# A change to a kernel

A Trainium2 kernel in raw Bass for eight cores. Each change is traced through the code before it is run; then its result is given, and at the end why.

## The reference

~~~python
import math
import jax
import jax.numpy as jnp
from jax import lax
import numpy as np
D_MODEL = 1024
BATCH = 16
SEQ = 2048
DEPTH = 1
DEC_BATCH = 4
DEC_SEQ = 4096
PAST_LEN = 128
D_FF = 2816
CHUNK = 128
A_WIDTH = 512
A_GROUPS = 8
A_GROUP_DIM = A_WIDTH // A_GROUPS
B_HEADS = 4
HEAD_DIM = 64
B_QK = B_HEADS * 2 * HEAD_DIM
B_V = B_HEADS * 2 * HEAD_DIM
Q_BLOCK = 128
N_BUCKETS = 32
MAX_DISTANCE = 128
IN_COLS = 2 * A_WIDTH + 2 * B_QK + B_V + 2 * D_MODEL
EPS = 1e-6
kernel_name = "hybrid_sgu_diffattn_macaron_encoder"
def rms_norm(x, g):
    xf = x.astype(jnp.float32)
    y = xf * lax.rsqrt(jnp.mean(xf * xf, axis=-1, keepdims=True) + EPS)
    return (y * g.astype(jnp.float32)).astype(x.dtype)
def swiglu_ffn(x, w_in, w_out):
    gate, up = jnp.split(x @ w_in, 2, axis=-1)
    return (jax.nn.silu(gate) * up) @ w_out
def rel_position_bucket(rel):
    half = N_BUCKETS // 2
    max_exact = half // 2
    bucket = jnp.where(rel > 0, half, 0).astype(jnp.int32)
    n = jnp.abs(rel)
    nf = jnp.maximum(n, 1).astype(jnp.float32)
    large = max_exact + (jnp.log(nf / max_exact) / math.log(MAX_DISTANCE / max_exact)
                         * (half - max_exact)).astype(jnp.int32)
    large = jnp.minimum(large, half - 1)
    return bucket + jnp.where(n < max_exact, n, large)
def spatial_gating(u, v, norm_g, w_s, b_s):
    B, S, _ = v.shape
    vc = rms_norm(v, norm_g).reshape(B, S // CHUNK, CHUNK, A_GROUPS, A_GROUP_DIM)
    s = jnp.einsum('gts,bcsgd->bctgd', w_s, vc) + b_s.T[None, None, :, :, None]
    return u * s.reshape(B, S, A_WIDTH)
def diff_attention(q, k, v, lam, rel_bias):
    B, S, H, _, dh = q.shape
    nq = S // Q_BLOCK
    qb = jnp.moveaxis(q.reshape(B, nq, Q_BLOCK, H, 2, dh), 1, 0)
    kpos = jnp.arange(S, dtype=jnp.int32)
    def one_block(args):
        qblk, start = args
        logits = jnp.einsum('bqhcd,bkhcd->bhcqk', qblk, k,
                            preferred_element_type=jnp.float32)
        qpos = start + jnp.arange(Q_BLOCK, dtype=jnp.int32)
        bias = rel_bias[rel_position_bucket(kpos[None, :] - qpos[:, None])].astype(jnp.float32)
        logits = logits + jnp.transpose(bias, (2, 0, 1))[None, :, None]
        p = jax.nn.softmax(logits, axis=-1)
        w = p[:, :, 0] - lam * p[:, :, 1]
        return jnp.einsum('bhqk,bkhe->bqhe', w.astype(v.dtype), v)
    starts = jnp.arange(nq, dtype=jnp.int32) * Q_BLOCK
    out = lax.map(one_block, (qb, starts))
    return jnp.moveaxis(out, 0, 1).reshape(B, S, H, 2 * dh)
def encoder_layer(x, layer_idx, rel_bias, ffn1_norm, ffn1_w_in, ffn1_w_out, mix_norm, w_in,
                  gate_bias, sgu_norm, sgu_w, sgu_b, q_norm, k_norm, lambda_q1, lambda_k1,
                  lambda_q2, lambda_k2, diff_subln, w_proj_a, w_proj_b, w_out,
                  ffn2_norm, ffn2_w_in, ffn2_w_out, final_norm):
    B, S, _ = x.shape
    x = x + 0.5 * swiglu_ffn(rms_norm(x, ffn1_norm), ffn1_w_in, ffn1_w_out)
    h = rms_norm(x, mix_norm)
    proj = h @ w_in
    c0 = 2 * A_WIDTH
    c1 = c0 + B_QK
    c2 = c1 + B_QK
    c3 = c2 + B_V
    uv, q, k, v, g = jnp.split(proj, [c0, c1, c2, c3], axis=-1)
    u, va = jnp.split(jax.nn.gelu(uv), 2, axis=-1)
    a_out = spatial_gating(u, va, sgu_norm, sgu_w, sgu_b)
    q = rms_norm(q.reshape(B, S, B_HEADS, 2, HEAD_DIM), q_norm) * (HEAD_DIM ** -0.5)
    k = rms_norm(k.reshape(B, S, B_HEADS, 2, HEAD_DIM), k_norm)
    v = v.reshape(B, S, B_HEADS, 2 * HEAD_DIM)
    lambda_init = 0.8 - 0.6 * math.exp(-0.3 * layer_idx)
    lam = (jnp.exp(jnp.sum(lambda_q1.astype(jnp.float32) * lambda_k1.astype(jnp.float32)))
           - jnp.exp(jnp.sum(lambda_q2.astype(jnp.float32) * lambda_k2.astype(jnp.float32)))
           + lambda_init)
    b_out = diff_attention(q, k, v, lam, rel_bias)
    b_out = (rms_norm(b_out, diff_subln) * (1.0 - lambda_init)).reshape(B, S, B_V)
    gates = jax.nn.sigmoid((g + gate_bias).astype(jnp.float32)).astype(x.dtype)
    g_a, g_b = jnp.split(gates, 2, axis=-1)
    merged = g_a * (a_out @ w_proj_a) + g_b * (b_out @ w_proj_b)
    x = x + merged @ w_out
    x = x + 0.5 * swiglu_ffn(rms_norm(x, ffn2_norm), ffn2_w_in, ffn2_w_out)
    return rms_norm(x, final_norm)
def setup_inputs(seed: int = 0) -> dict:
    key = jax.random.key(seed)
    ks = iter(jax.random.split(key, 40))
    nrm = lambda shape, s: jax.random.normal(next(ks), shape, jnp.float32) * s
    gain = lambda shape: 1.0 + nrm(shape, 0.01)
    L = DEPTH
    return {
        "x_prompt": nrm((BATCH, SEQ, D_MODEL), 1.0),
        "x_sample": nrm((DEC_BATCH, DEC_SEQ, D_MODEL), 1.0),
        "rel_bias": nrm((N_BUCKETS, B_HEADS), 0.5),
        "ffn1_norm": gain((L, D_MODEL)),
        "ffn1_w_in": nrm((L, D_MODEL, 2 * D_FF), D_MODEL ** -0.5),
        "ffn1_w_out": nrm((L, D_FF, D_MODEL), D_FF ** -0.5),
        "mix_norm": gain((L, D_MODEL)),
        "w_in": nrm((L, D_MODEL, IN_COLS), D_MODEL ** -0.5),
        "gate_bias": nrm((L, 2 * D_MODEL), 0.02),
        "sgu_norm": gain((L, A_WIDTH)),
        "sgu_w": nrm((L, A_GROUPS, CHUNK, CHUNK), CHUNK ** -0.5),
        "sgu_b": 1.0 + nrm((L, A_GROUPS, CHUNK), 0.02),
        "q_norm": gain((L, HEAD_DIM)),
        "k_norm": gain((L, HEAD_DIM)),
        "lambda_q1": nrm((L, HEAD_DIM), 0.1),
        "lambda_k1": nrm((L, HEAD_DIM), 0.1),
        "lambda_q2": nrm((L, HEAD_DIM), 0.1),
        "lambda_k2": nrm((L, HEAD_DIM), 0.1),
        "diff_subln": gain((L, 2 * HEAD_DIM)),
        "w_proj_a": nrm((L, A_WIDTH, D_MODEL), A_WIDTH ** -0.5),
        "w_proj_b": nrm((L, B_V, D_MODEL), B_V ** -0.5),
        "w_out": nrm((L, D_MODEL, D_MODEL), D_MODEL ** -0.5),
        "ffn2_norm": gain((L, D_MODEL)),
        "ffn2_w_in": nrm((L, D_MODEL, 2 * D_FF), D_MODEL ** -0.5),
        "ffn2_w_out": nrm((L, D_FF, D_MODEL), D_FF ** -0.5),
        "final_norm": gain((L, D_MODEL)),
    }
def reference(x_prompt, x_sample, rel_bias, ffn1_norm, ffn1_w_in, ffn1_w_out, mix_norm, w_in,
              gate_bias, sgu_norm, sgu_w, sgu_b, q_norm, k_norm, lambda_q1, lambda_k1,
              lambda_q2, lambda_k2, diff_subln, w_proj_a, w_proj_b, w_out,
              ffn2_norm, ffn2_w_in, ffn2_w_out, final_norm):
    y_prompt = x_prompt
    y_sample = x_sample
    for l in range(DEPTH):
        layer_params = (ffn1_norm[l], ffn1_w_in[l], ffn1_w_out[l], mix_norm[l], w_in[l],
                        gate_bias[l], sgu_norm[l], sgu_w[l], sgu_b[l], q_norm[l], k_norm[l],
                        lambda_q1[l], lambda_k1[l], lambda_q2[l], lambda_k2[l], diff_subln[l],
                        w_proj_a[l], w_proj_b[l], w_out[l], ffn2_norm[l], ffn2_w_in[l],
                        ffn2_w_out[l], final_norm[l])
        y_prompt = encoder_layer(y_prompt, l, rel_bias, *layer_params)
        y_sample = encoder_layer(y_sample, l, rel_bias, *layer_params)
    return (y_prompt, y_sample)
~~~

## The kernel

This version passes the check below. Parts that the changes do not touch are left out, as marked.

~~~python
import math
import numpy as np
import concourse.bass as bass
import concourse.mybir as mybir
from concourse.bass_utils import run_bass_kernel_spmd
from contextlib import ExitStack
F32 = mybir.dt.float32
BF16 = mybir.dt.bfloat16
AF = mybir.ActivationFunctionType
ALU = mybir.AluOpType
AX = mybir.AxisListType
D = 1024
DFF = 2816
EPS = 1e-6
GELU_A = math.sqrt(0.044715)
GELU_C = math.sqrt(2.0 / math.pi)
LAMBDA_INIT = 0.8 - 0.6 * math.exp(0.0)
NTOK = 6144
ARENA_BYTES = 210944
MASK = -30000.0
class Op:
    __slots__ = ("eng", "fn", "deps", "is_dma", "ch", "ch_idx", "signaled", "tick")
    def __init__(self, eng, fn, is_dma=False, ch=None):
        self.eng = eng
        self.fn = fn
        self.deps = []
        self.is_dma = is_dma
        self.ch = ch
        self.ch_idx = 0
        self.signaled = False
        self.tick = 0
class Prog:
    ENGS = ["pe", "act", "dve", "pool", "sp"]
    def __init__(self, nc):
        self.nc = nc
        self.ops = {e: [] for e in self.ENGS}
        self.last_w = {}
        self.readers = {}
        self.ch_ops = {}
        self.extent = {}
        self.alias = {}
        self.touched = {}
    def place(self, name, lo, hi):
        assert name not in self.extent, name
        self.alias[name] = []
        for other, (a, b) in self.extent.items():
            if a < hi and lo < b:
                self.alias[name].append(other)
                self.alias[other].append(name)
        self.extent[name] = (lo, hi)
    def add(self, eng, fn, reads=(), writes=(), dma_ch=None):
# ... lines 52 to 97 left out
    def emit(self, stack):
        nc = self.nc
        esem = {}
        for e in self.ENGS:
            if e == "sp":
                continue
            esem[e] = stack.enter_context(nc.semaphore("S_" + e))
        chsem = {}
        for i, ch in enumerate(self.ch_ops):
            chsem[ch] = stack.enter_context(nc.semaphore("D%d" % i))
# ... lines 108 to 142 left out
        def _(eng):
            run("pe", eng)
        @block.scalar
        def _(eng):
            run("act", eng)
        @block.vector
        def _(eng):
            run("dve", eng)
        @block.gpsimd
        def _(eng):
            run("pool", eng)
        @block.sync
        def _(eng):
            run("sp", eng)
class Ring:
    def __init__(self, bufs, seq, fill):
        self.seq = seq
        self.fill = fill
        self.loaded = 0
        self.used = 0
        self.where = []
        for i in bufs:
            self._issue(i)
    def _issue(self, buf):
        if self.loaded < len(self.seq):
            self.fill(buf, self.seq[self.loaded])
            self.where.append(buf)
            self.loaded += 1
    def get(self, piece):
        assert self.seq[self.used] == piece, (self.seq[self.used], piece)
        buf = self.where[self.used]
        self.used += 1
        return buf
    def release(self, buf):
        self._issue(buf)
class Recorder:
    def __init__(self):
        self.seq = []
    def get(self, piece):
        self.seq.append(piece)
        return 0
    def release(self, buf):
        pass
class Task:
    __slots__ = ("w", "fn", "deps", "at")
    def __init__(self, w, fn, deps):
        self.w = w
        self.fn = fn
        self.deps = list(deps)
        self.at = None
    def ready(self, now):
        return all(d.at is not None and (lag is None or d.at + lag <= now) for d, lag in self.deps)
class Clock:
    def __init__(self):
        self.now = 0.0
class Filler:
    def __init__(self, tasks, steps, clock, step_us, least_us):
        self.tasks = list(tasks)
        self.total = sum(t.w for t in tasks)
        self.steps = steps
        self.done = 0.0
        self.clock = clock
        self.step_us = step_us
        self.least_us = least_us
# ... lines 207 to 246 left out
def build_program():
    nc = bass.Bass("TRN2", target_bir_lowering=False)
    st = ExitStack()
    H = {}
# ... lines 251 to 259 left out
    ]:
        H[name] = nc.dram_tensor(name, list(shape), F32, kind="ExternalInput")
    y = nc.dram_tensor("y", [NTOK, D], F32, kind="ExternalOutput")
    x1d = nc.dram_tensor("x1d", [NTOK, D], F32)
    x2d = nc.dram_tensor("x2d", [NTOK, D], F32)
    hTd = nc.dram_tensor("hTd", [12, 128, 4096], BF16)
    gscr = nc.dram_tensor("gscr", [4, 128, 512], F32)
    wscr = nc.dram_tensor("wscr", [37, 128, 4096], BF16)
    def bc(h, n, off=0):
        return bass.AP(h, off, [[0, 128], [1, n]])
    with st:
        P = Prog(nc)
        arena = st.enter_context(nc.sbuf_tensor("arena", [128, ARENA_BYTES // 2], BF16))
        PS = [st.enter_context(nc.psum_tensor("ps%d" % i, [128, 1024], F32)) for i in range(4)]
        class Alloc:
            def __init__(self, base, limit=ARENA_BYTES):
                self.off = base
                self.limit = limit
            def __call__(self, name, dtype, shape):
# ... lines 279 to 288 left out
                if dtype == F32:
                    a = a.bitcast(F32)
                if len(shape) == 2:
                    a = a.rearrange("p (a b) -> p a b", a=shape[0])
                elif len(shape) == 3:
                    a = a.rearrange("p (a b c) -> p a b c", a=shape[0], b=shape[1])
                return a
        dry = [False]
        def A(*args, **kw):
            if not dry[0]:
                P.add(*args, **kw)
        def psbank(i):
            return PS[i // 2][:, (i % 2) * 512:(i % 2) * 512 + 512]
        def psbank_bf(i):
            return psbank(i).bitcast(BF16)
# ... lines 304 to 309 left out
        gk = fx("gk", F32, [1])
        gbias = fx("gbias", F32, [16])
        bsT = fx("bsT", F32, [8])
        wsT = fx("wsT", BF16, [8, 128])
        nlam = fx("nlam", F32, [1])
        cpos = fx("cpos", F32, [4])
        cneg = fx("cneg", F32, [4])
        cposm = fx("cposm", F32, [4])
        cnegm = fx("cnegm", F32, [4])
        parc = fx("parc", F32, [1])
        mhalf = fx("mhalf", F32, [8])
        strips = {}
        for side in ("neg", "pos"):
            for part in ("hi", "lo"):
                strips[(side, part)] = fx("strip_" + side + part, BF16, [4, 384])
        f_ss = fx("f_ss", F32, [8])
        f_rs = fx("f_rs", F32, [8])
        RBASE = fx.off
        TBASE = 96544
        fv = Alloc(RBASE)
        wout = fv("wout", BF16, [22, D])
        f_xb = [fv("f_xb%d" % i, F32, [D]) for i in range(3)]
        f_xn = [fv("f_xn%d" % i, BF16, [D]) for i in range(2)]
        xnT = [fv("xnT0", BF16, [8, 1024])]
        fwin = [fv("fwin%d" % i, BF16, [4096]) for i in range(2)]
        f_junk = fv("f_junk", BF16, [D])
        assert fv.off <= RBASE + TBASE
        fv.off = RBASE + TBASE
        xnT.append(fv("xnT1", BF16, [8, 1024]))
        fwin.append(fv("fwin2", BF16, [4096]))
        f_sg = [fv("f_sg%d" % i, F32, [512]) for i in range(2)]
        actT_lo = fv("actTlo", BF16, [11, 1024])
        late_off = fv.off
        actT_hi = fv("actThi", BF16, [11, 1024])
        f_xr = [fv("f_xr%d" % i, F32, [D]) for i in range(3)]
        hst_off = fv.off
        hst = fv("hst", BF16, [8, 512])
        gfin = Alloc(hst_off)("gfin", F32, [D])
        def act_of(slot):
            return (actT_lo, actT_hi)[slot // 11][:, slot % 11, :]
        def act_name(slot):
            return ("actTlo", "actThi")[slot // 11]
        tv = Alloc(RBASE)
        KT = tv("KT", BF16, [4, 4096])
        V = tv("V", BF16, [32, 4, 129])
        wvb_off = tv.off
        QT = [tv("QT%d" % i, BF16, [4, 512]) for i in range(2)]
        wvb = Alloc(wvb_off)("wvb", BF16, [4096])
        QS = [tv("QS%d" % i, BF16, [4, 512]) for i in range(2)]
        PT = [tv("PT%d" % i, BF16, [1024]) for i in range(3)]
        o_sb = tv("o_sb", F32, [2, 4, 129])
        t_o = tv("t_o", F32, [4, 128])
        t_osq = tv("t_osq", F32, [4, 128])
        assert tv.off == RBASE + TBASE
        thT = [tv("thT%d" % i, BF16, [8, 512]) for i in range(2)]
        wp = [tv("wp0", BF16, [4096])]
        hb0_off = tv.off
        obn = tv("obn", BF16, [4, 512])
        boT = tv("boT", BF16, [4, 512])
        assert tv.off == hb0_off + 8192
        hb0 = Alloc(hb0_off)("hb0", BF16, [8, 512])
        AT = [tv("AT%d" % i, BF16, [4, 512]) for i in range(3)]
        wp += [tv("wp%d" % i, BF16, [4096]) for i in range(1, 3)]
        t_r8 = tv("t_r8", F32, [8])
        t_os = tv("t_os", F32, [8])
        late_pre = tv.off
        t_xg = [tv("t_xg%d" % i, F32, [D]) for i in range(2)]
        t_sw = tv("t_sw", F32, [D])
        t_vn = tv("t_vn", BF16, [512])
        t_s1 = tv("t_s1", F32, [512])
        t_A = [tv("t_A%d" % i, BF16, [512]) for i in range(2)]
        t_vs = tv("t_vs", F32, [4])
        t_k8 = [tv("t_k8%d" % i, F32, [8]) for i in range(4)]
        early_pre = tv.off
        t_raw = [tv("t_raw%d" % i, F32, [512]) for i in range(3)]
        t_sq = [tv("t_sq%d" % i, F32, [512]) for i in range(2)]
        t_qn = [tv("t_qn%d" % i, BF16, [512]) for i in range(2)]
        t_qs = [tv("t_qs%d" % i, BF16, [512]) for i in range(2)]
        pv = Alloc(late_pre)
        t_xh = [pv("t_xh%d" % i, F32, [D]) for i in range(2)]
        pv = Alloc(early_pre)
        t_ta = [pv("t_ta%d" % i, F32, [512]) for i in range(2)]
        t_tb = [pv("t_tb%d" % i, F32, [512]) for i in range(2)]
        mT = pv("mT", BF16, [8, 512])
        tmp = Alloc(late_off)
        s_rb = tmp("s_rb", F32, [4])
        s_rbB = tmp("s_rbB", F32, [4, 128])
        s_oh = tmp("s_oh", F32, [512])
# ... lines 398 to 409 left out
        def load_gcol(i, nm):
            A("sp", lambda e: e.dma_start(
                out=gcol[:, i, :], in_=H[nm].ap().rearrange("o (k p) -> p (o k)", p=128),
                allow_slow_non_contiguous=True), writes=[("gcol", i)], dma_ch=("gcol", i))
        load_gcol(0, "ffn1_norm")
        conv = []
        def conv_dma(piece, dst, src):
            i = len(conv)
            def go():
                A("pool", lambda e: e.dma_start(out=dst, in_=src), writes=[("wscr", piece, i)], dma_ch=("cv", i % 6))
                conv_of.setdefault(piece, []).append(("wscr", piece, i))
            conv.append(go)
        conv_of = {}
        Q_P, U_P, VA_P, WK_P, WV_P, OC_P, WO_P = 22, 23, 24, 25, 26, 27, 35
        def conv_ffn(h, base):
            win = h.ap().rearrange("(k p) c -> p k c", p=128)
            for pc in range(11):
                d = wscr.ap()[base + pc].rearrange("p (k c) -> p k c", k=8)
                conv_dma(base + pc, d[:, :, 0:256], win[:, :, pc * 256:(pc + 1) * 256])
                conv_dma(base + pc, d[:, :, 256:512], win[:, :, DFF + pc * 256:DFF + (pc + 1) * 256])
# ... lines 430 to 451 left out
        def convert(n):
            for _ in range(n):
                if conv_next[0] < len(conv):
                    conv[conv_next[0]]()
                    conv_next[0] += 1
        def wload(bufs, nm):
            def fill(i, piece):
                n = 3072 if OC_P <= piece < WO_P else 4096
                A("sp", lambda e: e.dma_start(out=bufs[i][:, 0:n], in_=wscr.ap()[piece][:, 0:n]), reads=list(conv_of[piece]),
                  writes=[nm + str(i)], dma_ch=(nm, i))
            return fill
        nblk = [0]
        def rows(t, b):
            return t.ap()[b * 128:(b + 1) * 128, :]
        def rms_of(src, src_res, n, scale, junk, junk_res, ss, rs, key):
            A("dve", lambda e: e.memset(ss, 0.0), writes=[key])
            A("act", lambda e: e.activation(out=junk, in_=src, func=AF.Square, scale=scale, accum_out=ss),
              reads=[src_res, key], writes=[key, junk_res])
            A("pool", lambda e: e.tensor_scalar(out=ss, in0=ss, scalar1=EPS, scalar2=None, op0=ALU.add),
              reads=[key], writes=[key])
            A("pool", lambda e: e.tensor_tensor(out=rs, in0=ss, in1=mhalf[:, 0:1], op=ALU.pow),
              reads=[key, "mhalf"], writes=[key])
# ... lines 474 to 480 left out
            def scale():
                xn = f_xn[i % 2]
                A("act", lambda e: e.mul(out=xn, in_=src, mul=rs), reads=[src_res, key], writes=["f_xn%d" % (i % 2)])
# ... lines 484 to 488 left out
        def norm_b(i, gi, dst, dst_res):
            xn = f_xn[i % 2]
            bank = 6 + (i % 2)
            for k in range(8):
                A("pe", lambda e, k=k: e.transpose(out=psbank_bf(bank)[:, k * 128:(k + 1) * 128],
                                                   in_=xn[:, k * 128:(k + 1) * 128], identity=idb),
                  reads=["f_xn%d" % (i % 2), "idb"], writes=[("ps", bank)])
            A("dve", lambda e: e.tensor_tensor(
                out=dst, in0=psbank_bf(bank).rearrange("p (k t) -> p k t", k=8),
                in1=gcol[:, gi, :].unsqueeze(2).to_broadcast([128, 8, 128]), op=ALU.mult),
              reads=[("ps", bank), ("gcol", gi)], writes=[dst_res])
        xbn = [0]
        def x_load(src, b):
            i = xbn[0] % 3
            xbn[0] += 1
            A("sp", lambda e: e.dma_start(out=f_xb[i], in_=rows(src, b)),
              reads=[("x2", b)] if src is x2d else [], writes=["f_xb%d" % i], dma_ch=("xb", i))
            return i
        def ffn_stage(second, src, w_in_h, w_out_h, gi, base):
            wo_v = w_out_h.ap().rearrange("(k p) c -> p k c", p=128)
            def wout_load(q, n):
                A("pool", lambda e: e.dma_start(out=wout[:, 2 * q:2 * (q + n), :], in_=wo_v[:, 2 * q:2 * (q + n), :]),
                  writes=[("wout", i) for i in range(q, q + n)], dma_ch=("wout", q))
# ... lines 512 to 514 left out
            def fill(i, piece):
                if not direct[0]:
                    from_scratch(i, piece)
                    return
                direct[0] -= 1
                pc = piece - base
                w = fwin[i].rearrange("p (k c) -> p k c", k=8)
                for x in range(2):
                    A("pool", lambda e, x=x: e.dma_start(out=w[:, :, x * 256:(x + 1) * 256],
                                                         in_=win_v[:, :, x * DFF + pc * 256:x * DFF + (pc + 1) * 256]),
                      writes=["fwin%d" % i] if x == 0 else [("fwin%d" % i, 1)], dma_ch=("fwd", i, x))
            def keep(i, piece):
                A("sp", lambda e: e.dma_start(out=wscr.ap()[piece], in_=fwin[i]), reads=["fwin%d" % i, ("fwin%d" % i, 1)],
                  writes=[("wscr", piece, 0)], dma_ch=("fws", i))
                conv_of[piece] = [("wscr", piece, 0)]
# ... lines 530 to 535 left out
            def res_load(b):
                i = xrn[0] % 3
                xrn[0] += 1
                xr_of[b] = i
                A("sp", lambda e: e.dma_start(out=f_xr[i], in_=rows(src, b)),
                  reads=[("x2", b)] if second else [], writes=["f_xr%d" % i], dma_ch=("xr", i))
            def nload(b):
                loads[b] = x_load(src, b)
            def na(b, later=None):
                state[b] = norm_a(f_xb[loads[b]], "f_xb%d" % loads[b], later)
            def nb(b):
                c, j = b // 8, b % 8
                norm_b(state[b], gi, xnT[c % 2][:, :, j * 128:(j + 1) * 128], ("xnT%d" % (c % 2), j))
            def h_b(b, i):
                j = b % 4
                norm_b(i, 1, hst[:, :, j * 128:(j + 1) * 128], ("hst", j))
                if j == 3:
                    A("sp", lambda e: e.dma_start(out=hTd.ap()[b // 4], in_=hst.rearrange("p k t -> p (k t)")),
                      reads=[("hst", jj) for jj in range(4)], writes=[("hTd", b // 4)], dma_ch="hst")
# ... lines 555 to 579 left out
                    def do_na(b=b):
                        na(b)
                        if b + 3 < 8:
                            nload(b + 3)
# ... lines 584 to 689 left out
        def fbank():
            fbn[0] += 1
            return banks[0][fbn[0] % len(banks[0])]
        def proj_mm(bank, hT, hres, j, w, wres):
            for k in range(8):
                A("pe", lambda e, k=k: e.matmul(out=psbank(bank), lhsT=hT[:, k, j * 128:(j + 1) * 128], rhs=w[:, k, :],
                                                start=(k == 0), stop=(k == 7)), reads=[hres, wres], writes=[("ps", bank)])
        rawn = [0]
        tpn = [0]
        def chain(stages, first=()):
            out = []
            for k, (w, fn, lag) in enumerate(stages):
                out.append(Task(w, fn, [(out[-1], lag)] if k else list(first)))
            return out
        def qk_chain(get, j, dsts, dst_res, gcolq, gres, swap, first=()):
# ... lines 705 to 709 left out
            def s0():
                hT, hres, w, wres = get()
                b = fbank()
                proj_mm(b, hT, hres, j, w, wres)
                A("dve", lambda e: e.tensor_copy(out=raw, in_=psbank(b)), reads=[("ps", b)], writes=[rres])
            def s0b():
                A("act", lambda e: e.activation(out=sq, in_=raw, func=AF.Square), reads=[rres], writes=[sres])
            def s1():
                A("dve", lambda e: e.reduce_sum(out=k8, in_=sq.rearrange("p (g d) -> p g d", g=8), axis=AX.X), reads=[sres],
                  writes=[kres])
                A("pool", lambda e: e.tensor_scalar(out=k8, in0=k8, scalar1=1.0 / 64, scalar2=EPS, op0=ALU.mult, op1=ALU.add),
                  reads=[kres], writes=[kres])
                A("pool", lambda e: e.tensor_tensor(out=k8, in0=k8, in1=mhalf, op=ALU.pow), reads=[kres, "mhalf"],
                  writes=[kres])
# ... lines 724 to 741 left out
            def s3():
                b = fbank()
                srcs = [(qn, nres)] + ([(qs, nsres)] if swap == "both" else [])
                for x, (src, res) in enumerate(srcs):
                    for h in range(4):
                        A("pe", lambda e, x=x, h=h, src=src: e.transpose(
                            out=psbank_bf(b)[:, x * 512 + h * 128:x * 512 + (h + 1) * 128],
                            in_=src[:, h * 128:(h + 1) * 128], identity=idb), reads=[res, "idb"], writes=[("ps", b)])
                for x, (dst, res) in enumerate(zip(dsts, dst_res)):
                    A("dve", lambda e, x=x, dst=dst: e.tensor_scalar(
                        out=dst, in0=psbank_bf(b)[:, x * 512:(x + 1) * 512].rearrange("p (h t) -> p h t", h=4),
                        scalar1=gcolq, scalar2=None, op0=ALU.mult), reads=[("ps", b)] + gres, writes=[res])
# ... lines 754 to 764 left out
        def mix_begin():
            def hfill(i, t):
                A("sp", lambda e: e.dma_start(out=thT[i].rearrange("p k t -> p (k t)"), in_=hTd.ap()[t]),
                  reads=[("hTd", t)], writes=["thT%d" % i], dma_ch=("thT", i))
            mrings["h"] = Ring(range(2), seqs["h"], hfill)
            mrings["w"] = Ring([0], seqs["w"], wload(wp, "wp"))
            A("sp", lambda e: e.dma_start(out=wvb, in_=wscr.ap()[WV_P]), reads=list(conv_of[WV_P]), writes=["wvb"],
              dma_ch="wvb")
        def mix_stage(record):
# ... lines 774 to 784 left out
            A("dve", lambda e: e.memset(V[:, :, :, 128:129], 1.0), writes=[("V", b) for b in range(32)])
            def kv_tasks(t0, nt):
                cell = {}
                tasks = []
# ... lines 789 to 792 left out
                        def get(t=t, j=j, kb=kb):
                            if kb == 0:
                                cell["wk"] = wring.get(WK_P)
                            if j == 0:
                                cell["h"] = hring.get(t0 + t)
                            i = cell["h"]
                            return thT[i], "thT%d" % i, wp[cell["wk"]].rearrange("p (k c) -> p k c", k=8), "wp%d" % cell["wk"]
# ... lines 800 to 823 left out
            def pre_tasks(t, uv_first=()):
                cell = {}
                p = t % 2
                def get():
                    if "h" not in cell:
                        cell["h"] = hring.get(t) if t else 0
                    if "q" not in cell:
                        cell["q"] = wring.get(Q_P)
                    hT, hres = (thT[cell["h"]], "thT%d" % cell["h"]) if t else (hb0, "hb0")
                    return hT, hres, wp[cell["q"]].rearrange("p (k c) -> p k c", k=8), "wp%d" % cell["q"]
# ... lines 834 to 841 left out
                tasks.append(rel)
                nq = len(tasks)
                last = list(uv_first) or [(rel, 0)]
                for j in range(4):
# ... lines 846 to 848 left out
                def end():
                    wring.release(cell["u"])
                    wring.release(cell["v"])
                    if t:
                        hring.release(cell["h"])
# ... lines 854 to 858 left out
            def uv_chain(cell, t, j, first):
                p = t % 3
                xg, xres = t_xg[j % 2], "t_xg%d" % (j % 2)
                ab, ares = t_A[j % 2], "t_A%d" % (j % 2)
                vs, vres = t_vs[:, j:j + 1], ("t_vs", j)
                def mm(which, half):
                    hT, hres = (thT[cell["h"]], "thT%d" % cell["h"]) if t else (hb0, "hb0")
                    if j == 0:
                        cell[which] = wring.get(U_P if which == "u" else VA_P)
                    w = wp[cell[which]].rearrange("p (k c) -> p k c", k=8)
                    b = fbank()
                    proj_mm(b, hT, hres, j, w, "wp%d" % cell[which])
                    A("dve", lambda e: e.tensor_copy(out=xg[:, half * 512:(half + 1) * 512], in_=psbank(b)), reads=[("ps", b)],
                      writes=[xres])
                def a1():
                    A("act", lambda e: e.activation(out=t_sw, in_=xg, func=AF.Square, scale=GELU_A), reads=[xres],
                      writes=["t_sw"])
                def d1():
                    A("dve", lambda e: e.scalar_tensor_tensor(out=t_sw, in0=t_sw, scalar=1.0, in1=xg, op0=ALU.add,
                                                              op1=ALU.mult), reads=["t_sw", xres], writes=["t_sw"])
                def a2():
                    A("act", lambda e: e.activation(out=t_sw, in_=t_sw, func=AF.Tanh, scale=GELU_C), reads=["t_sw"],
                      writes=["t_sw"])
                def d2():
                    A("dve", lambda e: e.scalar_tensor_tensor(out=xg, in0=t_sw, scalar=1.0, in1=xg, op0=ALU.add,
                                                              op1=ALU.mult), reads=["t_sw", xres], writes=[xres])
                    A("dve", lambda e: e.memset(vs, 0.0), writes=[vres])
                def a3():
                    A("act", lambda e: e.activation(out=t_vn, in_=xg[:, 512:1024], func=AF.Square,
                                                    scale=0.5 / math.sqrt(512.0), accum_out=vs),
                      reads=[xres, vres], writes=[vres, "t_vn"])
                    A("pool", lambda e: e.tensor_scalar(out=vs, in0=vs, scalar1=EPS, scalar2=None, op0=ALU.add),
                      reads=[vres], writes=[vres])
                    A("pool", lambda e: e.tensor_tensor(out=vs, in0=vs, in1=mhalf[:, 0:1], op=ALU.pow),
                      reads=[vres, "mhalf"], writes=[vres])
                def d3():
                    A("dve", lambda e: e.scalar_tensor_tensor(out=t_vn, in0=xg[:, 512:1024], scalar=vs, in1=gsgu,
                                                              op0=ALU.mult, op1=ALU.mult),
                      reads=[xres, vres, "gsgu"], writes=["t_vn"])
                def p1():
                    b = fbank()
                    for g in range(8):
                        A("pe", lambda e, g=g: e.matmul(out=psbank(b)[:, g * 64:(g + 1) * 64], lhsT=wsT[:, g, :],
                                                        rhs=t_vn[:, g * 64:(g + 1) * 64], start=True, stop=True),
                          reads=["t_vn", "wsT"], writes=[("ps", b)])
                    A("dve", lambda e: e.tensor_tensor(out=t_s1.rearrange("p (g d) -> p g d", g=8),
                                                       in0=psbank(b).rearrange("p (g d) -> p g d", g=8),
                                                       in1=bsT.unsqueeze(2).to_broadcast([128, 8, 64]), op=ALU.add),
                      reads=[("ps", b), "bsT"], writes=["t_s1"])
                    A("dve", lambda e: e.scalar_tensor_tensor(out=ab, in0=xg[:, 0:512], scalar=0.5, in1=t_s1, op0=ALU.mult,
                                                              op1=ALU.mult), reads=["t_s1", xres], writes=[ares])
                def p2():
                    b = fbank()
                    for c in range(4):
                        A("pe", lambda e, c=c: e.transpose(out=psbank_bf(b)[:, c * 128:(c + 1) * 128],
                                                           in_=ab[:, c * 128:(c + 1) * 128], identity=idb),
                          reads=[ares, "idb"], writes=[("ps", b)])
                    A("act", lambda e: e.copy(out=AT[p][:, :, j * 128:(j + 1) * 128],
                                              in_=psbank_bf(b)[:, 0:512].rearrange("p (c t) -> p c t", c=4)),
                      reads=[("ps", b)], writes=[("AT%d" % p, j)])
                ch = chain([(1.73, lambda: mm("u", 0), 0), (1.73, lambda: mm("v", 1), 0), (0.0, a1, 3.5), (0.0, d1, 2.5),
                              (0.0, a2, 3.5), (0.0, d2, 2.5), (0.0, a3, 3.5), (0.0, d3, 3.0), (0.5, p1, 2.0),
                              (0.25, p2, 4.0)], first)
                for back, mine, theirs in ((1, 2, 5), (1, 6, 8), (2, 0, 8), (2, 8, 9)):
                    if len(uv_done) >= back:
                        ch[mine].deps.append((uv_done[-back][theirs], None))
                uv_done.append(ch)
                return ch
            def post_tasks(t, done_o, end):
# ... lines 928 to 930 left out
                def bo(j):
                    b = fbank()
                    for c in range(4):
                        A("pe", lambda e, c=c: e.transpose(out=psbank_bf(b)[:, c * 128:(c + 1) * 128],
                                                           in_=obn[:, j, c * 128:(c + 1) * 128], identity=idb),
                          reads=[("obn", c), "idb"], writes=[("ps", b)])
                    A("act", lambda e: e.copy(out=boT[:, :, j * 128:(j + 1) * 128],
                                              in_=psbank_bf(b)[:, 0:512].rearrange("p (c t) -> p c t", c=4)),
                      reads=[("ps", b)], writes=[("boT", j)])
                def gate(oc, which):
                    if which == 0 and oc == 0:
                        cell["h"] = hring.get(t)
                    if which == 0:
# ... lines 944 to 952 left out
                    A("act", lambda e: e.activation(out=tt[oc % 2], in_=psbank(b), func=AF.Tanh, scale=0.5,
                                                    bias=gbias[:, 8 * which + oc:8 * which + oc + 1]),
                      reads=[("ps", b), "gbias"], writes=[tres + str(oc % 2)])
                    if oc == 7 and which == 1:
                        hring.release(cell["h"])
                def branch(oc, which):
# ... lines 959 to 967 left out
                    A("dve", lambda e: e.scalar_tensor_tensor(out=tt[oc % 2], in0=tt[oc % 2], scalar=1.0, in1=psbank(b),
                                                              op0=ALU.add, op1=ALU.mult),
                      reads=[("ps", b), tres + str(oc % 2)], writes=[tres + str(oc % 2)])
                    if which == 1:
                        A("dve", lambda e: e.tensor_tensor(out=mT[:, oc, :], in0=t_ta[oc % 2], in1=t_tb[oc % 2], op=ALU.add),
                          reads=["t_ta%d" % (oc % 2), "t_tb%d" % (oc % 2)], writes=[("mT", oc)])
                        wring.release(cell["w"])
                    if oc == 5 and which == 1:
                        xload(0)
                        xload(1)
                def xload(j):
                    A("sp", lambda e: e.dma_start(out=t_xh[j % 2], in_=rows(x1d, 4 * t + j)),
                      reads=[("x1", 4 * t + j)], writes=["t_xh%d" % (j % 2)], dma_ch=("xh", j % 2))
                def wo(j, half):
                    xh, xres = t_xh[j % 2], "t_xh%d" % (j % 2)
                    if j == 0:
                        cell[half] = wring.get(WO_P + half)
# ... lines 985 to 991 left out
                    A("dve", lambda e: e.scalar_tensor_tensor(
                        out=xh[:, half * 512:(half + 1) * 512], in0=psbank(b), scalar=0.5,
                        in1=xh[:, half * 512:(half + 1) * 512], op0=ALU.mult, op1=ALU.add),
                      reads=[("ps", b), xres], writes=[xres])
                    if half == 1:
                        A("sp", lambda e: e.dma_start(out=rows(x2d, 4 * t + j), in_=xh), reads=[xres],
                          writes=[("x2", 4 * t + j)], dma_ch=("xq", j % 2))
                        if j < 2:
# ... lines 1000 to 1010 left out
                for oc in range(8):
                    for f, w in ((gate, 1.73), (branch, 0.87)):
                        for which in range(2):
                            tk = Task(w, lambda oc=oc, which=which, f=f: f(oc, which), last)
                            if (f, oc, which) == (branch, 0, 1):
                                tk.deps = tk.deps + [(last_bo, None)]
                            if (f, oc, which) == (branch, 5, 1) and uv_done:
                                tk.deps = tk.deps + [(uv_done[-1][8], None)]
                            tasks.append(tk)
                            last = [(tk, 0)]
                last = [(last[0][0], 2.0)]
                for j in range(4):
                    for half in range(2):
                        tk = Task(1.73, lambda half=half, j=j: wo(j, half), last)
                        tasks.append(tk)
                        last = [(tk, 0)]
                return tasks
            itn = [0]
            bo_of = [[]]
            def attention(t0, nt, before):
                npair = 2 * nt
                its = [(t, h, c, pr) for t in range(nt) for h in range(4) for c in range(2) for pr in range(npair)]
                per_tile = 8 * npair
                info = {}
                later = []
                combined = [None]
                def qk(i):
                    t, h, c, pr = its[i]
                    n = itn[0]
                    itn[0] += 1
                    pi, slot = n % 2, n % 3
                    q, qs = QT[(t0 + t) % 2], QS[(t0 + t) % 2]
                    qn = "QT%d" % ((t0 + t) % 2), "QS%d" % ((t0 + t) % 2)
                    bands = []
                    for x in range(2):
                        kb = 2 * pr + x
                        d = kb - 4 * t
                        side = "neg" if d <= 1 else "pos"
                        i0, i1 = max(0, d - 1), min(3, d + 1)
                        band = None
                        if i0 <= i1:
                            sc0 = 128 * (1 - (d - i0))
                            nb = 128 * (i1 - i0 + 1)
                            band = (128 * i0, nb, side, sc0)
                        bands.append(band)
                        rw = (c if x == 0 else 1 - c) * 64
                        bank = 2 * pi + x
                        A("pe", lambda e, x=x, kb=kb, rw=rw, bank=bank, band=band: e.matmul(
                            out=psbank(bank), lhsT=KT[rw:rw + 64, h, kb * 128:(kb + 1) * 128],
                            rhs=(q, qs)[x][rw:rw + 64, h, :], start=True, stop=(band is None)),
                          reads=[("KT", kb)] + [(qn[x], j) for j in range(4)], writes=[("ps", bank)])
                    for x, band in enumerate(bands):
                        if band is None:
                            continue
                        c0, nb, side, sc0 = band
                        bank = 2 * pi + x
                        for part in ("hi", "lo"):
                            A("pe", lambda e, part=part, bank=bank, c0=c0, nb=nb, side=side, sc0=sc0: e.matmul(
                                out=psbank(bank)[:, c0:c0 + nb], lhsT=idb, rhs=strips[(side, part)][:, h, sc0:sc0 + nb],
                                start=False, stop=(part == "lo")),
                              reads=["idb", "strip_" + side + part], writes=[("ps", bank)])
                    far = 2 * pr - 4 * t <= 1
                    cross = nt == 8 and (2 * pr) // 16 != t // 4
                    bt, br = (((cpos, "cpos"), (cneg, "cneg")), ((cposm, "cposm"), (cnegm, "cnegm")))[cross][far]
                    A("act", lambda e: e.activation(out=PT[slot], in_=PS[pi][:, :], func=AF.Exp, bias=bt[:, h:h + 1]),
                      reads=[("ps", 2 * pi), ("ps", 2 * pi + 1), br], writes=["PT%d" % slot])
                    info[i] = slot
                def pv(i):
                    t, h, c, pr = its[i]
                    slot = info.pop(i)
                    for x in range(2):
                        kb = 2 * pr + x
                        for qb in range(4):
                            bank = 4 if qb < 3 else 5
                            oc = (qb % 3) * 129
                            A("pe", lambda e, x=x, kb=kb, qb=qb, bank=bank, oc=oc: e.matmul(
                                out=psbank(bank)[:, oc:oc + 129], lhsT=PT[slot][:, x * 512 + qb * 128:x * 512 + (qb + 1) * 128],
                                rhs=V[:, kb, h, :], start=(kb == 0 and qb % 3 == 0), stop=(kb == 2 * npair - 1),
                                skip_group_check=True), reads=["PT%d" % slot, ("V", kb)], writes=[("ps", bank)])
                    if pr == npair - 1:
                        ov = o_sb[:, c].rearrange("p q d -> p (q d)")
                        A("dve", lambda e: e.tensor_copy(out=ov[:, 0:387], in_=psbank(4)[:, 0:387]), reads=[("ps", 4)],
                          writes=[("o_sb", c)])
                        A("dve", lambda e: e.tensor_copy(out=ov[:, 387:516], in_=psbank(5)[:, 0:129]), reads=[("ps", 5)],
                          writes=[("o_sb", c)])
                        if c == 1:
                            later.extend(combine(h))
                def combine(h):
                    os = [("o_sb", 0), ("o_sb", 1)]
                    def c1():
                        A("dve", lambda e: e.reciprocal(out=t_r8.rearrange("p (c q) -> p c q", c=2), in_=o_sb[:, :, :, 128]),
                          reads=os, writes=["t_r8"])
                        A("dve", lambda e: e.tensor_scalar(out=t_r8[:, 4:8], in0=t_r8[:, 4:8], scalar1=nlam[:, 0:1],
                                                           scalar2=None, op0=ALU.mult), reads=["t_r8", "nlam"],
                          writes=["t_r8"])
                        A("dve", lambda e: e.tensor_tensor(out=t_o, in0=o_sb[:, 0, :, 0:128],
                                                           in1=t_r8[:, 0:4].unsqueeze(2).to_broadcast([128, 4, 128]),
                                                           op=ALU.mult), reads=os + ["t_r8"], writes=["t_o"])
                    def c2():
                        for qb in range(4):
                            A("dve", lambda e, qb=qb: e.scalar_tensor_tensor(
                                out=t_o[:, qb, :], in0=o_sb[:, 1, qb, 0:128], scalar=t_r8[:, 4 + qb:5 + qb], in1=t_o[:, qb, :],
                                op0=ALU.mult, op1=ALU.add), reads=os + ["t_r8", "t_o"], writes=["t_o"])
                    def c3():
                        A("dve", lambda e: e.tensor_tensor(out=t_osq, in0=t_o, in1=t_o, op=ALU.mult), reads=["t_o"],
                          writes=["t_osq"])
                        A("dve", lambda e: e.reduce_sum(out=t_os[:, 0:4], in_=t_osq, axis=AX.X), reads=["t_osq"],
                          writes=["t_os"])
                        A("pool", lambda e: e.tensor_scalar(out=t_os[:, 0:4], in0=t_os[:, 0:4], scalar1=1.0 / 128, scalar2=EPS,
                                                            op0=ALU.mult, op1=ALU.add), reads=["t_os"], writes=["t_os"])
                        A("pool", lambda e: e.tensor_tensor(out=t_os[:, 4:8], in0=t_os[:, 0:4], in1=mhalf[:, 0:4], op=ALU.pow),
                          reads=["t_os", "mhalf"], writes=["t_os"])
                    def c4():
                        assert h or all(tk.at is not None for tk in bo_of[0])
                        for qb in range(4):
                            A("dve", lambda e, qb=qb: e.scalar_tensor_tensor(
                                out=obn[:, qb, h * 128:(h + 1) * 128], in0=t_o[:, qb, :], scalar=t_os[:, 4 + qb:5 + qb],
                                in1=gsub, op0=ALU.mult, op1=ALU.mult), reads=["t_os", "t_o", "gsub"], writes=[("obn", h)])
                    return [c1, c2, c3, lambda: None, c4]
                banks[0] = filler_banks
                qk(0)
                qk(1)
                for t in range(nt):
                    tasks = []
                    last = []
                    post = []
                    if t == 0:
                        tasks = list(before)
                    if t + 1 < nt:
                        qt, uv, end = pre_tasks(t0 + t + 1)
                        tasks += qt + uv
                        last = [(end, 0)]
                    if t > 0:
                        done_o = Task(0.0, lambda: None, [])
                        post = post_tasks(t0 + t - 1, [(done_o, 1.0)], last)
                        combined[0] = done_o
                    elif t0 > 0:
                        post = post_tasks(t0 - 1, [], last)
                    bo_of[0] = post[:4]
                    filler = Filler(post[:4] + tasks + post[4:], per_tile - 6 if post else per_tile // 3,
                                    clock, 0.9, 1.15)
                    for s in range(per_tile):
                        i = t * per_tile + s
                        if i + 2 < len(its):
                            qk(i + 2)
                        pv(i)
                        if later:
                            later.pop(0)()
                        if combined[0] is not None and s >= 2 and not later:
                            combined[0].at = clock.now
                            combined[0] = None
                        filler.step(s, its[i][3] == npair - 1)
                    assert not filler.tasks, len(filler.tasks)
                while later:
                    later.pop(0)()
                banks[0] = all_banks
            banks[0] = all_banks
            if not record:
                A("sp", lambda e: e.dma_start(out=hb0.rearrange("p k t -> p (k t)"), in_=hTd.ap()[0]), reads=[("hTd", 0)],
                  writes=["hb0"], dma_ch="hb0")
            kv = kv_tasks(0, 4)
            qt, uv, end = pre_tasks(0, [(kv[12], 0.0)])
# ... lines 1173 to 1176 left out
            qt, uv, end = pre_tasks(4)
            n = len(kv) * 7 // 8
            qt[0].deps.append((kv[n - 6], None))
            run_tasks(kv[:n] + qt + kv[n:], clock)
# ... lines 1181 to 1188 left out
        def pload(out, src, res, slow=False):
            pn[0] += 1
            A("sp", lambda e: e.dma_start(out=out, in_=src, allow_slow_non_contiguous=slow), writes=[res],
              dma_ch=("par", pn[0]))
        def small_loads():
# ... lines 1194 to 1203 left out
            for half in range(2):
                pload(gq[half * 64:(half + 1) * 64, :], H["q_norm"].ap().rearrange("o d -> d o"), ("gq", half))
                pload(gk[half * 64:(half + 1) * 64, :], H["k_norm"].ap().rearrange("o d -> d o"), ("gk", half))
            pload(bsT, H["sgu_b"].ap().rearrange("g t -> t g"), "bsT", True)
            pload(gbias, H["gate_bias"].ap().rearrange("o (k p) -> p (o k)", p=128), "gbias", True)
            load_gcol(1, "mix_norm")
            load_gcol(2, "ffn2_norm")
        def small_rb():
            for h in range(4):
                A("dve", lambda e, h=h: e.memset(s_rbB[0:32, h, :], 0.0), writes=[("s_rbB", h)])
                A("dve", lambda e, h=h: e.tensor_scalar(out=s_rbB[0:32, h, :], in0=s_rbB[0:32, h, :], scalar1=s_rb[0:32, h:h + 1],
                                                        scalar2=None, op0=ALU.add),
                  reads=["s_rb", ("s_rbB", h)], writes=[("s_rbB", h)])
            A("dve", lambda e: e.tensor_copy(out=s_wb, in_=s_w), reads=["s_w"], writes=["s_wb"])
# ... lines 1218 to 1231 left out
        def small_math():
            for res, t, f in ((("gq", 0), gq, 0.125), ("gbias", gbias, 0.5), ("gsgu", gsgu, 0.5),
                              ("gsub", gsub, 1.0 - LAMBDA_INIT)):
                rr = [res] + ([("gq", 1)] if res == ("gq", 0) else [])
                A("dve", lambda e, t=t, f=f: e.tensor_scalar(out=t, in0=t, scalar1=f, scalar2=None, op0=ALU.mult),
                  reads=rr, writes=rr)
            for dst, dres, src, sres in ((cposm, "cposm", cpos, "cpos"), (cnegm, "cnegm", cneg, "cneg")):
# ... lines 1239 to 1298 left out
_CACHE = {}
# ... lines 1300 to 1344 left out
~~~

## The check

Each version is built for the chip and then run in the instruction-level simulator with its race detector on. The run must end, and the outputs must be finite and agree with the reference within bounds. A version can fail by a data race, a semaphore race, a deadlock, NaN or inf, wrong values, a read of memory that it has not written, or a refusal by the build. The simulator fills memory that was never written with NaN and refuses most reads of bytes that still belong to an earlier tile.

## Change 1, to the kernel above

~~~diff
--- before.py
+++ after.py
@@ -1029,6 +1029,7 @@
             bo_of = [[]]
             def attention(t0, nt, before):
                 npair = 2 * nt
+                pairs = nt == 4
                 its = [(t, h, c, pr) for t in range(nt) for h in range(4) for c in range(2) for pr in range(npair)]
                 per_tile = 8 * npair
                 info = {}
@@ -1151,7 +1152,11 @@
                                     clock, 0.9, 1.15)
                     for s in range(per_tile):
                         i = t * per_tile + s
-                        if i + 2 < len(its):
+                        if pairs:
+                            if i % 2 == 0 and i + 2 < len(its):
+                                qk(i + 2)
+                                qk(i + 3)
+                        elif i + 2 < len(its):
                             qk(i + 2)
                         pv(i)
                         if later:
~~~

### Trace

1. Hunk 1 adds `pairs = nt == 4` inside `attention`. It touches no memory. Hunk 2 changes the steady-state issue of `qk`. With `pairs` true, an even `i` issues `qk(i + 2)` and `qk(i + 3)` before `pv(i)`, and an odd `i` issues none. With `pairs` false the old line stays. The objects written are `PS[pi]` (banks 0 to 3), `PT0` to `PT2`, `info` and the counter `itn`.

2. Is `pairs` ever true? The call to `attention` stands in left-out lines. The printed code has `kv_tasks(0, 4)`, then `pre_tasks(4)`, and `NTOK` 6144 gives 12 tiles of 512. The reference has sequences of 2048 (4 tiles) and 4096 (8 tiles), and `cross = nt == 8 and ...` tells the two uses apart. A call with `nt` 4 for the first four tiles is the reading these lines support.

3. Are all pairs issued exactly once? For `nt` 4, `npair` is 8, `per_tile` is 64 and `len(its)` is 256. The prologue issues 0 and 1. Trip 0 issues 2 and 3, trip 100 issues 102 and 103, trip 252 issues 254 and 255. At trip 254, `i + 2` is 256, so nothing is issued. The count is even, so `qk(i + 3)` never indexes past `its`. `info.pop(i)` always finds its key.

4. PSUM banks: `pi = n % 2`. At trip 0, `qk(2)` writes banks 0 and 1, which exp 0 reads, and `qk(3)` writes banks 2 and 3, which exp 1 reads. Both exps were recorded earlier with `reads=[("ps", 2 * pi), ("ps", 2 * pi + 1), br]`, so the matmuls that write those banks have a named dependence on them. `pv` uses banks 4 and 5 only. This closes on those resource names; the body of `add` is partly left out.

5. PT slots: `slot = n % 3`, and the activation has `writes=["PT%d" % slot]`. The old code at trip i had live slots i, i+1 and i+2, three distinct ones. Does the new order still fit in three?
   - Prologue: `qk(0)` writes PT0, `qk(1)` writes PT1.
   - Trip 0: `qk(2)` writes PT2. `qk(3)` has n = 3, slot 0, and writes PT0. Only then does `pv(0)` pop slot 0 and read `PT[0]`.
   - So `pv(0)` multiplies pair 3's probabilities with `V[:, 0]` and `V[:, 1]`.
   - Trip 1: `pv(1)` reads PT1, still pair 1. Correct.
   - Trip 2: `qk(4)` writes PT1, `qk(5)` writes PT2, then `pv(2)` reads PT2 and gets pair 5.
   - Trip 3: `pv(3)` reads PT0, pair 3. Correct.
   - Trip 6: `qk(9)` overwrites PT0 before `pv(6)`; pair 9 belongs to c = 1, pr = 1, another softmax map.
   - Trip 252: `qk(255)` overwrites slot 0, then `pv(252)` reads it.
   Every even pair but the last, 254, takes the data of the pair three later.

6. Is this overwrite a race? `pv(0)` is recorded after exp 3 and reads the name `"PT0"`, whose latest recorded writer is exp 3. A dependence by name makes `pv(0)` wait for exp 3. Exp 0 and exp 3 both write the name `"PT0"`, so a dependence by name makes exp 3 wait for exp 0 as well. The wrong instruction's data is read in a well ordered way, so a race report has no unordered pair here.

7. Can it deadlock? `pv(0)` waits for exp 3, which waits for `qk(3)`'s matmuls. Those sit earlier on PE than `pv(0)` and wait only for exp 1, which needs `qk(1)`. No edge points to a later PE instruction. At a later trip exp i+2 also waits for readers of its slot, at most `pv(i-1)` or earlier, all ahead on PE, and exp i+3 waits for exp i, ahead on ACT. No cycle.

8. Tile boundary: at s = 62 both first pairs of the next tile are issued, the second one step sooner than before. The first already read all of the next `QT` and `QS` at that point, so the filler had to have recorded those writes.

9. Finite? Exp outputs are positive and finite, and column 128 of V is 1.0, so the denominators stay positive. PT0 was written before its read. No NaN follows.

10. Size: about half the key blocks get weights belonging to other keys, in every head of the first four tiles. The numerator is then rms-normalised by `combine`, so a small attention mean does not hide the error; it enters `x2d` at the branch's full scale.

11. Weighing: the slot overwrite is certain on every schedule and leaves ordered, finite data. The forecast is wrong values in the 2048-token output, with no earlier failure seen.

Verdict before the run: it gives wrong values (chance of passing: 3 in 100).

### Result

The version gave wrong values.

~~~text
output 0 (16, 2048, 1024): relative error 1.953e-01 (under 2e-2 is asked for); farthest at (4, 1330, 328): 1.2936128377914429 for -0.33221951127052307
output 1 (4, 4096, 1024): relative error 3.779e-03 (under 2e-2 is asked for); farthest at (2, 3471, 727): 0.22807399928569794 for 0.20738479495048523
~~~

## Trying a fix

Step 5 found it: on even trips `qk(i + 3)` refills the slot that `pv(i)` still has to read. Hence output 0 at 1.953e-01, while output 1 stays at 3.779e-03. The repair is to record `pv(i)` before that refill; `PT` then needs only three slots.

~~~diff
--- before.py
+++ after.py
@@ -1153,11 +1153,10 @@
                     for s in range(per_tile):
                         i = t * per_tile + s
-                        if pairs:
-                            if i % 2 == 0 and i + 2 < len(its):
-                                qk(i + 2)
-                                qk(i + 3)
-                        elif i + 2 < len(its):
+                        if not pairs and i + 2 < len(its):
                             qk(i + 2)
                         pv(i)
+                        if pairs and i % 2 == 0 and i + 2 < len(its):
+                            qk(i + 2)
+                            qk(i + 3)
                         if later:
                             later.pop(0)()
~~~

After an even `pv(i)`, the live pairs are i+1, i+2 and i+3, which occupy three different slots. Exp i+3 follows the read of its slot by name, and banks 0 to 3 keep their order. No space is added. The two `qk` calls stay adjacent. The remaining risk is a boundary fault hidden by the wrong values: at s = 62 both calls read the next `QT` and `QS`, but the first already did so at this filler position. Chance of passing: 95 in 100.

The patched version passed the check.

The patched version passed, though it was not run on a chip. It cures the fault: both adjacent `qk` calls stay, each refill recorded after the read. It gives up the change's earlier issue: on PE, `pv(i)` on even trips stands ahead of `qk(i + 2)`, where even the kernel before the change had that call first. The other place is a fourth `PT` buffer and modulus, with `TBASE` raised; whether the arena holds it rests on left-out lines.

## Why change 1 failed

The deciding rule is from the code: with both calls ahead of `pv(i)`, pairs i to i+3 are live together, while `slot = n % 3` gives `n` and `n + 3` one buffer. That spoils 127 of 256 pairs. The kernel before the change records at most `qk(i + 2)` before `pv(i)`, so three slots sufficed. A chip would also be harmed: the program itself names the overwritten buffer.

The trace in hindsight. The forecast of wrong values was right. Step 5 decided it by running the slots by hand. One side claim is false: step 7 says the matmuls of `qk(3)` "wait only for exp 1", but they also have `reads=[("KT", kb)] + [(qn[x], j) for j in range(4)]`; the conclusion of no cycle stands with the run having ended. Step 2 inferred the `nt` 4 call from left-out lines, and the result bears it out: output 0 alone went bad. Steps 4 and 6 rested on the left-out body of `add`; no race was reported, which agrees with them. The patched version also passed with the boundary order of step 8, where both calls at s = 62 still precede that trip's filler step.

To carry over. When a software pipeline issues its producer further ahead, count the buffers live at the deepest point of the new order, here i to i+3, and compare that with the modulus that picks the slot. Dependences kept by buffer name order a premature overwrite but do not make its data right.
